# A change to a kernel

A Trainium2 kernel in raw Bass. Each change is traced through the code before it is run; then its result is given, and at the end why.

## The inputs

From the reference program:

~~~python
D_MODEL = 1024
BATCH = 1
SEQ = 1024
DEPTH = 2
N_MIXERS = 3
NORM_EPS = 1e-6
ROPE_THETA = 10000.0
RET_HEADS = 4
RET_QK_DIM = D_MODEL // RET_HEADS
RET_V_DIM = 2 * D_MODEL // RET_HEADS
RET_CHUNK = 128
LRU_WIDTH = -(-(4 * D_MODEL // 3) // 256) * 256
LRU_BLOCKS = 8
LRU_BLOCK_W = LRU_WIDTH // LRU_BLOCKS
LRU_C = 8.0
CONV_WIDTH = 4
SWA_HEAD_DIM = 64
SWA_Q_HEADS = D_MODEL // SWA_HEAD_DIM
SWA_KV_HEADS = 4
SWA_GROUP = SWA_Q_HEADS // SWA_KV_HEADS
SWA_WINDOW = 128
SWA_BLOCK = 128
FFN_HIDDEN = -(-(8 * D_MODEL // 3) // 256) * 256
N_RET = len(range(0, DEPTH, N_MIXERS))
N_LRU = len(range(1, DEPTH, N_MIXERS))
N_SWA = len(range(2, DEPTH, N_MIXERS))
kernel_name = 'hybrid_retention_rglru_swa_sink_decoder'
~~~

The reference program's inputs, by name, type and shape:

~~~text
x: float32 [1, 1024, 1024]
positions: int32 [1, 1024]
mix_norm: float32 [2, 1024]
ffn_norm: float32 [2, 1024]
final_norm: float32 [1024]
ret_w_in: float32 [1, 1024, 6144]
ret_w_out: float32 [1, 2048, 1024]
lru_w_in: float32 [1, 1024, 3072]
lru_conv_w: float32 [1, 4, 1536]
lru_conv_b: float32 [1, 1536]
lru_w_r: float32 [1, 8, 192, 192]
lru_b_r: float32 [1, 8, 192]
lru_w_i: float32 [1, 8, 192, 192]
lru_b_i: float32 [1, 8, 192]
lru_lambda: float32 [1, 1536]
lru_w_out: float32 [1, 1536, 1024]
swa_w_qkv: float32 [0, 1024, 1536]
swa_b_qkv: float32 [0, 1536]
swa_sinks: float32 [0, 16]
swa_w_out: float32 [0, 1024, 1024]
swa_b_out: float32 [0, 1024]
ffn_w_gu: float32 [2, 1024, 5632]
ffn_w_down: float32 [2, 2816, 1024]
~~~

## The kernel

This version passes the check below. Parts that the changes do not touch are left out, as marked.

~~~python
from contextlib import ExitStack
import concourse.bass as bass
from concourse import mybir
from concourse.alu_op_type import AluOpType as ALU
ACT = mybir.ActivationFunctionType
AX_X = mybir.AxisListType.X
F32 = mybir.dt.float32
F32R = mybir.dt.float32r
I32 = mybir.dt.int32
P = 128
D = 1024
S = 1024
KT = D // P
SB = S // P
BANK = 512
EPS = 1e-6
HEADS = 4
DK = D // HEADS
DV = 2 * D // HEADS
LRU = 1536
BLOCK_W = LRU // 8
GT = 3
GROUPS = LRU // (GT * P)
FFN = 2816
CT = 2
CHUNKS = FFN // (CT * P)
RING = 3
# ... lines 28 to 36 left out
NORM_JOBS = 16
JB_NORM = [0]
JB_RET = NORM_JOBS
JB_NORM.append(JB_RET + HEADS * HEAD_JOBS)
JB_FFN = [JB_NORM[1] + NORM_JOBS]
JB_NORM.append(JB_FFN[0] + CHUNKS * CHUNK_JOBS)
JB_LRU = JB_NORM[2] + NORM_JOBS
L_FIRST, L_TURN, L_LAST = 24, 40, 16
# ... lines 45 to 56 stand in the diff
        self.sem, self.base, self.n, self.turn, self.per = sem, 0, 0, None, 0
    def loop(self, turn, per):
        self.turn, self.per, self.start = turn, per, self.n
    def end(self, turns):
        assert self.n - self.start == self.per, (self.n - self.start, self.per)
        self.n = self.start + self.per * turns
        self.turn = None
    def up(self, ins):
        self.n += 1
        ins.then_inc(self.sem, 1)
# ... lines 67 to 69 left out
def build(nc, x, positions, mix_norm, ffn_norm, final_norm, ret_w_in, ret_w_out, lru_w_in, lru_conv_w,
# ... lines 71 to 73 left out
    with ctx:
        def sb(name, cols, dt=F32, stack=ctx):
            return stack.enter_context(nc.sbuf_tensor(name, [P, cols], dt))
        def sem(name):
            return ctx.enter_context(nc.semaphore(name))
        X = sb("residual", SB * D)
        h_hi, h_lo = sb("h_hi", KT * S, F32R), sb("h_lo", KT * S, F32R)
        raw = sb("w_raw", RING * 512)
        w_hi, w_lo = sb("w_hi", RING * 512, F32R), sb("w_lo", RING * 512, F32R)
        T = sb("tmp", 3 * 512)
        R3 = sb("gate_buf", 8 * 512)
        dk = sb("decay_sb", 520)
# ... lines 86 to 92 stand in the diff
        with ExitStack() as one:
            wri_hi, wri_lo = sb("wri_hi", 2304, F32R, one), sb("wri_lo", 2304, F32R, one)
            uc, wri_raw = sb("uc", 3072, F32, one), sb("wri_raw", 1152, F32, one)
        with ExitStack() as one:
            scr = sb("scratch", 9216, F32, one)
        with ExitStack() as one:
            pos = sb("pos", 1024, I32, one)
            turns_i = sb("turns_i", 1024, I32, one)
        b_hi, b_lo = sb("b_hi", SCORE_COLS, F32R), sb("b_lo", SCORE_COLS, F32R)
        assert SCORE_COLS == 4608
        ps = ctx.enter_context(nc.psum_tensor("ps", [P, 8 * BANK], F32))
# ... lines 104 to 109 stand in the diff
            return R3[:, i * 512:(i + n) * 512]
        spare = [xn[:, c:c + 512] for c in (GT * S, GT * S + 512, 4096 + GT * S)]
        r_buf = (t(0), r3(6), dk[:, 0:512], spare[0])
        i_buf = (t(1), spare[1], spare[2])
        s_buf = (r3(7), t(2))
        x_in = [sem(f"x_in{i}") for i in range(SB)]
        vec_in, pos_in, fn_in = sem("vec_in"), sem("pos_in"), sem("fn_in")
        raw_in = [sem(f"raw_in{i}") for i in range(RING)]
        w_rounded, w_ready, w_begun = sem("w_rounded"), sem("w_ready"), sem("w_begun")
# ... lines 119 to 126 stand in the diff
        s_rounded, s_ready = sem("s_rounded"), sem("s_ready")
        g_sig = sem("g_sig")
        v_rounded = sem("v_rounded")
        o_sq, o_var, o_root, o_ready = sem("o_sq"), sem("o_var"), sem("o_root"), sem("o_ready")
        ot_rounded = sem("ot_rounded")
        f_sig, f_rounded, f_ready = sem("f_sig"), sem("f_rounded"), sem("f_ready")
        lam_e, lam_sp = sem("lam_e"), sem("lam_sp")
        wri_in, wri_zero, wri_round, wri_ready = (
            sem("wri_in"), sem("wri_zero"), sem("wri_round"), sem("wri_ready"))
        u_rounded, u_ready = sem("u_rounded"), sem("u_ready")
        gelu_done, gc_ready = sem("gelu_done"), sem("gc_ready")
        r_sig, i_sig, r_tanh, a_exp, t_root = (
            sem("r_sig"), sem("i_sig"), sem("r_tanh"), sem("a_exp"), sem("t_root"))
        l_scan, y_out, y_rounded, y_ready = (
            sem("l_scan"), sem("y_out"), sem("y_rounded"), sem("y_ready"))
        out_ready, out_done = sem("out_ready"), sem("out_done")
# ... lines 143 to 148 stand in the diff
                               (C_CONV, 48, lru_conv_w[0].rearrange("j (k p) -> (j k) p", p=P)),
                               (C_CONVB, 12, lru_conv_b[0].rearrange("(k p) -> k p", p=P)),
                               (C_BR, 12, lru_b_r[0].rearrange("b c -> (b c)").rearrange("(k p) -> k p", p=P)),
                               (C_BI, 12, lru_b_i[0].rearrange("b c -> (b c)").rearrange("(k p) -> k p", p=P)),
                               (C_LAM, 12, lru_lambda[0].rearrange("(k p) -> k p", p=P))):
# ... lines 154 to 161 stand in the diff
                dst = raw[:, slot * 512:(slot + 1) * 512]
                if len(src.shape) == 3:
                    dst = dst.rearrange("p (k n) -> p k n", k=4)
                sp.dma_start(dst, src).then_inc(raw_in[slot], 16)
            def rows(w, kh, col):
# ... lines 167 to 169 left out
            def head(h, first):
                for j in range(HEAD_UNITS):
                    if j < 8:
                        tile, kh = j // 2, j % 2
                        src = rows(ret_w_in[0], kh, (tile // 2) * D + h * DK + (tile % 2) * P)
                    elif j < 24:
                        k = (j - 8) % 8
                        off = (2 * D + HEADS * DV) if j < 16 else 2 * D
                        src = ret_w_in[0][k * P:(k + 1) * P, bass.ds(off + h * DV, DV)]
                    else:
                        nh, k = (j - 24) // 4, (j - 24) % 4
                        src = ret_w_out[0][bass.ds(h * DV + k * P, P), nh * 512:(nh + 1) * 512]
                    load(j % RING, src, None if first and j < RING else
                         last(h * HEAD_UNITS + j, j, not first))
# ... lines 184 to 186 left out
            def ffn(layer):
                def chunk(c, restart):
                    for j in range(CHUNK_UNITS):
                        if j < 8:
                            tile, up, kh = j // 4, (j // 2) % 2, j % 2
                            src = rows(ffn_w_gu[layer], kh, up * FFN + c * (CT * P) + tile * P)
                        else:
                            nh, k = (j - 8) // 2, j % 2
                            src = ffn_w_down[layer][bass.ds(c * (CT * P) + k * P, P), nh * 512:(nh + 1) * 512]
                        load(j % RING, src, last(UB_FFN[layer] + c * CHUNK_UNITS + j, j, restart))
# ... lines 197 to 200 left out
            def gates(g, w, n, behind=None):
                sp.wait_ge(wri_ready, n)
                sp.wait_ge(wri_zero, 1)
# ... lines 204 to 208 left out
                for dst, src in pieces:
                    if behind is not None and dst is pieces[-1][0]:
                        sp.wait_ge(w_ready, behind)
                    sp.dma_start(dst, src).then_inc(wri_in, 16)
            def into(g, gate, u0, waited=False):
                for j in range(6):
                    tile, kh = j // 2, j % 2
                    src = rows(lru_w_in[0], kh, (0 if gate else LRU) + g * (GT * P) + tile * P)
                    load(j % RING, src, None if waited and j == 0 else last(u0 + j, j, False))
# ... lines 218 to 226 left out
            with sp.Fori(1, GROUPS) as g:
                u0 = UB_LRU + g * 18 - 6
                into(g, False, u0)
                gates(g, lru_w_r, 2 * g, last(u0 + 6, 0, False))
                into(g, True, u0 + 6, waited=True)
# ... lines 232 to 235 left out
            sp.wait_ge(psum_free, JB_NORM[3])
            sp.dma_start(scr[:, 0:D], final_norm.rearrange("(a n) -> a n", a=1).to_broadcast([P, D]))\
              .then_inc(fn_in, 16)
            for s in range(SB):
                sp.wait_ge(out_ready, s + 1)
                sp.dma_start(out[0, s * P:(s + 1) * P, :], xn[:, s * D:(s + 1) * D]).then_inc(out_done, 16)
            sp.wait_ge(out_done, 16 * SB)
        @block.gpsimd
        def _(pool):
            nc.gpsimd.memset(ident[:], 0.0).then_inc(ident_ready, 1)
# ... lines 246 to 250 left out
            def split(slot, loads, u, used):
# ... lines 252 to 256 left out
                nc.gpsimd.tensor_copy(w_hi[:, cut], raw[:, cut]).then_inc(w_rounded, 1)
                pool.wait_ge(w_rounded, u + 1)
                nc.gpsimd.tensor_tensor(w_lo[:, cut], raw[:, cut], w_hi[:, cut].bitcast(F32),
                                        ALU.subtract).then_inc(w_ready, 1)
            def head(h, first):
                for j in range(HEAD_UNITS):
                    u, slot = h * HEAD_UNITS + j, j % RING
                    used = None if first and j < RING else u if j < 2 else u - 1
                    split(slot, 16 * (h * (11 if slot < 2 else 10) + j // RING + 1), u, used)
# ... lines 266 to 268 left out
            landed = [HEADS * (11 if slot < 2 else 10) for slot in range(RING)]
            def units(n, u0, before, restart=False):
                for j in range(n):
                    split(j % RING, 16 * (before[j % RING] + j // RING + 1), u0 + j,
                          u0 + j - (0 if restart and j < 2 else 1))
            def ffn(layer, landed):
                def chunk(c, restart):
                    units(CHUNK_UNITS, UB_FFN[layer] + c * CHUNK_UNITS, [c * 4 + n for n in landed], restart)
                chunk(0, layer == 0)
                with pool.Fori(1, CHUNKS) as c:
# ... lines 279 to 285 stand in the diff
                touch(wri_raw[:, 0:1])
                cut = slice(at * 1152, (at + 1) * 1152)
                nc.gpsimd.tensor_copy(wri_hi[:, cut], wri_raw[:]).then_inc(wri_round, 1)
                pool.wait_ge(wri_round, n + 1)
                nc.gpsimd.tensor_tensor(wri_lo[:, cut], wri_raw[:], wri_hi[:, cut].bitcast(F32),
                                        ALU.subtract).then_inc(wri_ready, 1)
            units(6, UB_LRU, landed)
            gates(0, 0, 0)
            units(6, UB_LRU + 6, [n + 2 for n in landed])
            gates(0, 1, 1)
            with pool.Fori(1, GROUPS) as g:
                u0 = UB_LRU + g * 18 - 6
                now = [n + g * 6 - 2 for n in landed]
                units(6, u0, now)
                pool.wait_ge(psum_full, JB_LRU + L_FIRST + (g - 1) * L_TURN + 1)
# ... lines 301 to 307 left out
        def _(pe):
            def free(e):
                pe.wait_ge(psum_free, e - 7)
            def three(o, l_hi, l_lo, r_hi, r_lo, start, stop, begins=False):
                m = nc.tensor.matmul(o, l_hi, r_hi, start=start, stop=False)
                if begins:
                    m.then_inc(w_begun, 1)
                nc.tensor.matmul(o, l_hi, r_lo, start=False, stop=False)
                return nc.tensor.matmul(o, l_lo, r_hi, start=False, stop=stop)
            def rows_unit(j, u, kh, banks):
                pe.wait_ge(w_ready, u + 1)
                for kk in range(4):
                    w = slice((j % RING) * 512 + kk * P, (j % RING) * 512 + (kk + 1) * P)
                    for hf in range(2):
# ... lines 322 to 324 left out
                        if kh == 1 and kk == 3:
                            m.then_inc(psum_full, 1)
            def cols_unit(j, u, k, nk, l_hi, l_lo, at, e0, base, ready=None):
                pe.wait_ge(w_ready, u + 1)
                w = slice((j % RING) * 512, (j % RING + 1) * 512)
                for s in range(SB):
                    if k == 0:
                        free(base + e0 + s)
                    if ready is not None:
                        pe.wait_ge(ready[0], ready[1](s))
                    c = at + s * P
                    m = three(bank(e0 + s), l_hi[:, c:c + P], l_lo[:, c:c + P], w_hi[:, w], w_lo[:, w],
# ... lines 337 to 373 stand in the diff
                    if i == 0:
                        pe.wait_ge(qk_ready, h * 8 + 8)
                    free(base + J_S + i)
                    for d in range(2):
                        kc, qc = (2 + d) * S + c * P, d * S + q
                        m = three(bank(J_S + i, 0, n), a_hi[:, kc:kc + P], a_lo[:, kc:kc + P],
                                  a_hi[:, qc:qc + n], a_lo[:, qc:qc + n], d == 0, d == 1)
                    m.then_inc(psum_full, 1)
                for k in range(KT):
                    cols_unit(16 + k, ub + 16 + k, k, KT, h_hi, h_lo, k * S, J_V, base)
                pe.wait_ge(s_ready, h * 16 + 16)
                for s in range(SB):
                    free(base + J_O + s)
                    pe.wait_ge(psum_free, base + J_V + s + 1)
# ... lines 388 to 393 left out
                    m.then_inc(psum_full, 1)
                for s in range(SB):
                    free(base + J_T + s)
                    pe.wait_ge(o_ready, h * 8 + s + 1)
                    for d in range(4):
                        m = nc.tensor.transpose(bank(J_T + s, d * P, P),
                                                R3[:, s * 512 + d * P:s * 512 + (d + 1) * P], ident[:])
                    m.then_inc(psum_full, 1)
                for nh in range(2):
                    for k in range(4):
# ... lines 404 to 428 stand in the diff
                    for tile in range(GT):
                        for m_i in range(2):
                            e = e0 + (hf * GT + tile) * 2 + m_i
                            free(base + e)
                            if hf == 0 and m_i == 0 and tile < 2:
                                pe.wait_ge(u_ready, 3 * g + 2 + tile)
                            for kt in MEETS[tile]:
                                w = slice(m_i * 1152 + kt * 384 + tile * P, m_i * 1152 + kt * 384 + (tile + 1) * P)
                                r = slice(kt * S + hf * 512, kt * S + (hf + 1) * 512)
                                m = three(bank(e), wri_hi[:, w], wri_lo[:, w], u_hi[:, r], u_lo[:, r],
                                          kt == MEETS[tile][0], kt == MEETS[tile][-1])
                            m.then_inc(psum_full, 1)
            def lru_outof(g, u0, base, e0, nh, y_hi, y_lo):
                for k in range(GT):
                    j = nh * 3 + k
# ... lines 444 to 450 stand in the diff
                base, u0 = JB_LRU + L_FIRST + (g - 1) * L_TURN, UB_LRU + g * 18 - 6
                lru_into(u0, base, 0)
                lru_into(u0 + 6, base, 6)
                for nh in range(2):
                    lru_outof(g - 1, u0 + 12, base, L_OUT + 8 * nh, nh, a_hi, a_lo)
                lru_gates(g, base, L_RI, a_hi, a_lo)
            base, u0 = JB_LRU + L_FIRST + (GROUPS - 2) * L_TURN, UB_LRU + (GROUPS - 1) * 18 - 6
            lru_into(u0, base, 0)
            lru_into(u0 + 6, base, 6)
            lru_outof(GROUPS - 2, u0 + 12, base, L_OUT, 0, a_hi, a_lo)
            lru_gates(GROUPS - 1, base, L_RI_LAST, h_hi, h_lo)
# ... lines 462 to 507 stand in the diff
                nc.scalar.activation(scr[:, (4 + i) * S:(5 + i) * S], scr[:, (2 + i) * S:(3 + i) * S],
                                     ACT.Sin).then_inc(table_out, 1)
                act.wait_ge(table_out, i + 1)
                act.dma_start(rope_dram[i], scr[:, (4 + i) * S:(5 + i) * S]).then_inc(rope_saved, 16)
            act.wait_ge(lam_e, 1)
            nc.scalar.activation(small[:, 12:24], small[:, 0:12], ACT.Exp).then_inc(lam_sp, 1)
            act.wait_ge(rope_saved, 32)
            with act.Fori(0, HEADS) as h:
                base = JB_RET + h * HEAD_JOBS
                act.wait_ge(psum_full, base)
                act.dma_start(R3[:, 0:S], rope_dram[1]).then_inc(rope_in, 16)
                act.dma_start(R3[:, S:2 * S], rope_dram[0]).then_inc(rope_in, 16)
# ... lines 520 to 526 left out
                for s in range(SB):
# ... lines 528 to 530 left out
                    if s >= 3:
                        act.wait_ge(psum_free, base + J_G + s - 2)
                    nc.scalar.activation(t(s % 3), bank(J_G + s), ACT.Sigmoid).then_inc(g_sig, 1)
                for i, (c, q, n) in enumerate(SCORES):
                    act.wait_ge(psum_free, base + J_S + i + 1)
                    nc.scalar.activation(b_hi[:, SCORE_AT[i]:SCORE_AT[i] + n], T[:, (i % 3) * 512:(i % 3) * 512 + n],
                                         ACT.Copy).then_inc(s_rounded, 1)
                for s in range(SB):
                    full(base + J_V + s)
                    nc.scalar.activation(a_hi[:, s * 512:(s + 1) * 512], bank(J_V + s), ACT.Copy)\
                        .then_inc(v_rounded, 1)
                act.wait_ge(s_ready, h * 16 + 16)
                load_sqrt()
                for s in range(SB):
                    full(base + J_O + s)
                    if s >= 3:
                        act.wait_ge(o_sq, h * 8 + s - 2)
# ... lines 548 to 554 stand in the diff
                                         bank(J_T + s).rearrange("p (d n) -> p d n", d=4), ACT.Copy)\
                        .then_inc(ot_rounded, 1)
            def ffn(layer):
                with act.Fori(0, CHUNKS) as c:
                    base, n = JB_FFN[layer] + c * CHUNK_JOBS, (layer * CHUNKS + c) * 4
                    def rounded(i):
                        act.wait_ge(psum_free, base + 2 * i + 2)
                        at = (i // 2) * S + (i % 2) * 512
                        nc.scalar.activation(a_hi[:, at:at + 512], r3(4 + i), ACT.Copy).then_inc(f_rounded, 1)
                    for tile in range(CT):
                        for hf in range(2):
                            i = tile * 2 + hf
                            act.wait_ge(psum_full, base + 4 * tile + hf + 1)
                            nc.scalar.activation(r3(i), bank(4 * tile + 2 * hf), ACT.Sigmoid).then_inc(f_sig, 1)
# ... lines 569 to 580 left out
            def u_round(g, base, u_hi, begun=None, full_to=None):
                for tile in range(GT):
                    if begun is not None and tile < 2:
                        act.wait_ge(w_begun, begun + tile)
                    elif full_to is not None:
                        act.wait_ge(psum_full, full_to)
                    act.wait_ge(psum_free, base + 2 * tile + 2)
                    nc.scalar.activation(u_hi[:, tile * S:(tile + 1) * S], uc[:, tile * S:(tile + 1) * S],
                                         ACT.Copy).then_inc(u_rounded, 1)
            def gate_chain(g, base, e0, y_hi):
                def gates(i):
# ... lines 592 to 595 left out
                    nc.scalar.activation(r_buf[i % 4], bank(e0 + 2 * i), ACT.Sigmoid,
                                         bias=gc_gate[:, 15 + tile:16 + tile]).then_inc(r_sig, 1)
                    full(base + e0 + 2 * i + 1)
                    if i >= 3:
                        act.wait_ge(psum_free, base + e0 + 2 * i - 4)
                    nc.scalar.activation(i_buf[i % 3], bank(e0 + 2 * i + 1), ACT.Sigmoid,
                                         bias=gc_gate[:, 18 + tile:19 + tile]).then_inc(i_sig, 1)
                def tanh_exp(items):
                    for i in items:
# ... lines 605 to 607 left out
                        nc.scalar.activation(s_buf[i % 2], r_buf[i % 4], ACT.Tanh,
                                             scale=gc_gate[:, 21 + i % GT:22 + i % GT]).then_inc(r_tanh, 1)
                    for i in items:
                        act.wait_ge(r_tanh, 6 * g + i + 1)
                        nc.scalar.activation(r_buf[i % 4], r_buf[i % 4], ACT.Exp,
                                             scale=gc_gate[:, i % GT:i % GT + 1]).then_inc(a_exp, 1)
                def roots(items):
                    for i in items:
                        nc.scalar.activation(s_buf[i % 2], s_buf[i % 2], ACT.Sqrt).then_inc(t_root, 1)
                def y_round(items):
                    for i in items:
                        act.wait_ge(y_out, 6 * g + i + 1)
                        act.wait_ge(psum_full, base + e0 + (6 if i < GT else 12))
# ... lines 621 to 641 left out
            gate_chain(0, JB_LRU, 12, a_hi)
            with act.Fori(1, GROUPS - 1) as g:
                base = JB_LRU + L_FIRST + (g - 1) * L_TURN
                gelu(g, base, 6)
                u_round(g, base, a_hi, UB_LRU + g * 18 - 6 + 12 + GT + 2, base + L_RI)
                gate_chain(g, base, L_RI, a_hi)
            base = JB_LRU + L_FIRST + (GROUPS - 2) * L_TURN
            gelu(GROUPS - 1, base, 6)
            u_round(GROUPS - 1, base, h_hi, None, base + L_OUT)
# ... lines 651 to 664 stand in the diff
            def link(ins):
                step.up(ins)
                dve.wait_ge(dve_step, step.now())
# ... lines 668 to 692 stand in the diff
            dve.wait_ge(pos_in, 32)
            ang, tmp, rs, rc = (scr[:, i * S:(i + 1) * S] for i in (6, 7, 2, 3))
            link(nc.vector.tensor_copy(tmp, pos[:]))
            link(TS(ang, tmp, invf[:], None, ALU.mult))
            parts = (6.28125, 0.00193500518798828125, 3.01991598196e-07)
            for unit in (4096.0, 1.0):
                link(TS(tmp, ang, 1.0 / (6.283185307179586 * unit), None, ALU.mult))
                link(nc.vector.tensor_copy(turns_i[:], tmp))
                link(nc.vector.tensor_copy(tmp, turns_i[:]))
                for part in parts:
                    link(STT(ang, tmp, -part * unit, ang, ALU.mult, ALU.add))
            TS(rs, ang, 3.1415925, -3.1415925, ALU.min, ALU.max).then_inc(table_arg, 1)
            dve.wait_ge(table_arg, 1)
            link(STT(rc, rs, -1.0, rs, ALU.mult, ALU.max))
            TS(rc, rc, -1.0, 1.5707963267948966, ALU.mult, ALU.add).then_inc(table_arg, 1)
            lam = cols[:, C_LAM:C_LAM + 12]
            link(TS(small[:, 24:36], lam, -1.0, None, ALU.mult))
            TT(small[:, 0:12], lam, small[:, 24:36], ALU.min).then_inc(lam_e, 1)
# ... lines 711 to 725 left out
            def add(e, le, s, nh):
                c = slice(s * D + nh * 512, s * D + (nh + 1) * 512)
                full(e)
                TT(X[:, c], bank(le), X[:, c], ALU.add).then_inc(psum_free, 1)
            with dve.Fori(0, HEADS) as h:
# ... lines 731 to 733 left out
                for pair in range(2):
# ... lines 735 to 737 left out
                    dve.wait_ge(psum_full, e + 2)
                    TT(ac[0], bank(b), cs[0], ALU.mult)
                    TT(as_[0], bank(b), sn[0], ALU.mult).then_inc(psum_free, 1)
                    TT(ac[1], bank(b + 2), cs[1], ALU.mult)
                    TT(as_[1], bank(b + 2), sn[1], ALU.mult)
                    dve.wait_ge(psum_full, e + 4)
                    TT(bs[0], bank(b + 1), sn[0], ALU.mult)
                    TT(bc[0], bank(b + 1), cs[0], ALU.mult).then_inc(psum_free, 1)
                    TT(bs[1], bank(b + 3), sn[1], ALU.mult).then_inc(psum_free, 1)
                    dve.wait_ge(psum_free, e + 3)
                    TT(ac[0], ac[0], bs[0], ALU.subtract).then_inc(rope_out, 1)
                    dve.wait_ge(rope_out, n + 1)
                    TT(bc[1], bank(b + 3), cs[1], ALU.mult).then_inc(psum_free, 1)
                    TT(as_[0], bc[0], as_[0], ALU.add).then_inc(rope_out, 1)
                    TT(ac[1], ac[1], bs[1], ALU.subtract).then_inc(rope_out, 1)
                    dve.wait_ge(psum_free, e + 4)
                    TT(as_[1], bc[1], as_[1], ALU.add).then_inc(rope_out, 1)
# ... lines 755 to 761 left out
                for s in range(SB):
                    dve.wait_ge(g_sig, h * 8 + s + 1)
                    i = TT(r3(s), bank(J_G + s), t(s % 3), ALU.mult)
                    i.then_inc(psum_free, 1)
                dve.wait_ge(decay_in, h * 16 + 16)
                for i in range(len(SCORES) + 1):
                    if i < len(SCORES):
# ... lines 769 to 771 left out
                        else:
                            dve.wait_ge(psum_free, base + J_S)
# ... lines 774 to 779 left out
                        k.then_inc(psum_free, 1)
                    if i:
                        n, a = SCORES[i - 1][2], SCORE_AT[i - 1]
                        dve.wait_ge(s_rounded, h * 16 + i)
                        TT(b_lo[:, a:a + n], T[:, ((i - 1) % 3) * 512:((i - 1) % 3) * 512 + n],
                           b_hi[:, a:a + n].bitcast(F32), ALU.subtract).then_inc(s_ready, 1)
                for s in range(SB):
                    dve.wait_ge(v_rounded, h * 8 + s + 1)
                    c = slice(s * 512, (s + 1) * 512)
                    i = TT(a_lo[:, c], bank(J_V + s), a_hi[:, c].bitcast(F32), ALU.subtract)
                    i.then_inc(psum_free, 1)
                for s in range(SB):
# ... lines 792 to 798 stand in the diff
                for s in range(SB):
                    TS(r3(s), r3(s), rstd[:, s:s + 1], None, ALU.mult).then_inc(o_ready, 1)
                for s in range(SB):
                    dve.wait_ge(ot_rounded, h * 8 + s + 1)
                    cut = (slice(None), slice(None), slice(s * P, (s + 1) * P))
                    i = TT(b_lo[:, 0:4096].rearrange("p (d n) -> p d n", d=4)[cut],
                           bank(J_T + s).rearrange("p (d n) -> p d n", d=4),
                           b_hi[:, 0:4096].rearrange("p (d n) -> p d n", d=4)[cut].bitcast(F32), ALU.subtract)
                    i.then_inc(psum_free, 1)
# ... lines 808 to 811 left out
            def ffn(layer):
                with dve.Fori(0, CHUNKS) as c:
                    base, n = JB_FFN[layer] + c * CHUNK_JOBS, (layer * CHUNKS + c) * 4
                    for tile in range(CT):
                        for hf in range(2):
# ... lines 817 to 819 left out
                            k.then_inc(psum_free, 1)
                            dve.wait_ge(psum_free, base + 4 * tile + 2 * hf + 1)
                            full(base + 4 * tile + 2 + hf)
                            k = TT(r3(4 + i), r3(4 + i), bank(4 * tile + 2 * hf + 1), ALU.mult)
                            k.then_inc(psum_free, 1)
# ... lines 825 to 839 left out
            def conv(g, base, e0):
                link(take(gc_conv, g))
                for tile in range(GT):
# ... lines 843 to 852 left out
                    i.then_inc(psum_free, 2)
            def gelu_seen(g, e0):
                for tile in range(GT):
                    dve.wait_ge(gelu_done, 3 * g + tile + 1)
                    nc.vector.memset(small[:, 64 + tile:65 + tile], 0.0).then_inc(psum_free, 2)
            def u_split(g, u_hi, u_lo, tiles=range(GT)):
                for tile in tiles:
                    c = slice(tile * S, (tile + 1) * S)
                    dve.wait_ge(u_rounded, 3 * g + tile + 1)
                    TT(u_lo[:, c], uc[:, c], u_hi[:, c].bitcast(F32), ALU.subtract).then_inc(u_ready, 1)
            def gate_chain(g, y_hi, y_lo, meanwhile=None):
                def cut(i):
                    return slice(i % GT * S + i // GT * 512, i % GT * S + i // GT * 512 + 512)
                def gated(items):
                    for i in items:
                        dve.wait_ge(i_sig, 6 * g + i + 1)
                        TT(uc[:, cut(i)], uc[:, cut(i)], i_buf[i % 3], ALU.mult).then_inc(psum_free, 2)
                def scans(items):
                    first = step.now()
# ... lines 872 to 875 left out
                    for j, i in enumerate(items):
                        dve.wait_ge(dve_step, first + j + 1)
                        step.up(TT(uc[:, cut(i)], uc[:, cut(i)], s_buf[i % 2], ALU.mult))
                    for j, i in enumerate(items):
                        dve.wait_ge(dve_step, first + j + 3)
# ... lines 881 to 885 left out
                    for j, i in enumerate(items):
                        dve.wait_ge(l_scan, 6 * g + i + 1)
                        TT(R3[:, cut(i)], uc[:, cut(i)], R3[:, cut(i)], ALU.mult).then_inc(y_out, 1)
# ... lines 889 to 894 left out
                TS(gc_gate[:, 0:3], gc_gate[:, 21:24], -2.0, None, ALU.mult).then_inc(gc_ready, 1)
# ... lines 896 to 929 left out
            for s in range(SB):
                add(base + L_OUT + s, L_OUT + s, s, 0)
            def second_half_out():
                for s in range(SB):
                    add(base + L_RI_LAST + 12 + s, L_RI_LAST + 12 + s, s, 1)
            gate_chain(GROUPS - 1, h_hi, h_lo, second_half_out)
            for nh in range(2):
                for s in range(SB):
                    add(base + L_TURN + nh * 8 + s, nh * 8 + s, s, nh)
            norm(3)
# ... lines 940 to 950 stand in the diff
                    STT(xn[:, s * D:(s + 1) * D], X[:, s * D:(s + 1) * D], rstd[:, s:s + 1], fn,
                        ALU.mult, ALU.mult).then_inc(out_ready, 1)
INS = ["x", "positions", "mix_norm", "ffn_norm", "final_norm", "ret_w_in", "ret_w_out", "lru_w_in",
       "lru_conv_w", "lru_conv_b", "lru_w_r", "lru_b_r", "lru_w_i", "lru_b_i", "lru_lambda", "lru_w_out",
       "ffn_w_gu", "ffn_w_down"]
def constants():
    import numpy as np
    freq = np.float32(10000.0) ** (-np.arange(P, dtype=np.float32) * np.float32(2.0) / np.float32(DK))
    log_gamma = np.log1p(-(2.0 ** (-5.0 - np.arange(HEADS, dtype=np.float64))))
# ... lines 960 to 964 left out
def kernel(**inputs):
# ... lines 966 to 971 left out
    for name, a in {**given, **constants()}.items():
        arrays[f"in_{name}"] = a
        args.append(nc.dram_tensor(f"in_{name}", a.shape, mybir.dt.from_np(a.dtype), kind="ExternalInput").ap())
# ... lines 975 to 978 left out
~~~

## The check

Each version is built for the chip and then run in the instruction-level simulator with its race detector on. The run must end, and the outputs must be finite and agree with the reference within bounds. A version can fail by a data race, a semaphore race, a deadlock, NaN or inf, wrong values, a read of memory that it has not written, or a refusal by the build. The simulator fills memory that was never written with NaN and refuses most reads of bytes that still belong to an earlier tile.

## Change 1, to the kernel above

~~~diff
--- before.py
+++ after.py
@@ -45,12 +45,14 @@
 JB_NORM.append(JB_LRU + L_FIRST + (GROUPS - 1) * L_TURN + L_LAST)
 JB_FFN.append(JB_NORM[3] + NORM_JOBS)
 JOBS = JB_FFN[1] + CHUNKS * CHUNK_JOBS
+JB_NORM.append(JOBS)
 L_OUT, L_RI, L_RI_LAST = 12, 28, 20
 HEAD_UNITS, CHUNK_UNITS = 32, 12
 UB_FFN = [HEADS * HEAD_UNITS]
 UB_LRU = UB_FFN[0] + CHUNKS * CHUNK_UNITS
 UB_FFN.append(UB_LRU + GROUPS * 18)
 UNITS = UB_FFN[1] + CHUNKS * CHUNK_UNITS
+FIRST, FIRST_LRU = (0, 2), (0, 1)
 C_MIX, C_FFN, C_CONV, C_CONVB, C_BR, C_BI, C_LAM = 0, 16, 32, 80, 92, 104, 116
 class Tally:
     def __init__(self, sem):
@@ -86,7 +88,8 @@
         ident = sb("ident", P)
         cols = sb("cols", P)
         gc_conv, gc_gate = sb("gc_conv", 24), sb("gc_gate", 24)
-        ssq, rstd, invf, small = sb("ssq", 8), sb("rstd", 8), sb("invf", 1), sb("small", 72)
+        ssq, rstd, invf, small = sb("ssq", 16), sb("rstd", 8), sb("invf", 1), sb("small", 72)
+        eps = small[:, 70:71]
         with ExitStack() as one:
             xn = sb("xn", SB * D, F32, one)
         a_hi, a_lo = sb("a_hi", 4096, F32R), sb("a_lo", 4096, F32R)
@@ -104,6 +107,9 @@
         rope_dram = nc.dram_tensor("rope_tables", (2, P, S), F32, kind="Internal").ap()
         def bank(e, a=0, n=BANK):
             return ps[:, (e % 8) * BANK + a:(e % 8) * BANK + a + n]
+        def nbank(n, i):
+            b = [b for b in range(8) if b not in (FIRST_LRU if n == 2 else FIRST)][i % 6]
+            return ps[:, b * BANK:(b + 1) * BANK]
         def t(i):
             return T[:, i * 512:(i + 1) * 512]
         def r3(i, n=1):
@@ -119,8 +125,9 @@
         ident_ready, vec_T, cols_ready = sem("ident_ready"), sem("vec_T"), sem("cols_ready")
         psum_full, psum_free = sem("psum_full"), sem("psum_free")
         dve_step, act_step = sem("dve_step"), sem("act_step")
-        n_sq, n_var, n_root, xn_ready, h_rounded = (
-            sem("n_sq"), sem("n_var"), sem("n_root"), sem("xn_ready"), sem("h_rounded"))
+        n_sq, n_sq_dve, n_var, n_root, n_rstd = (
+            sem("n_sq"), sem("n_sq_dve"), sem("n_var"), sem("n_root"), sem("n_rstd"))
+        xn_dve, xn_act, h_rounded = sem("xn_dve"), sem("xn_act"), sem("h_rounded")
         table_arg, table_out, rope_saved = sem("table_arg"), sem("table_out"), sem("rope_saved")
         rope_in, decay_in = sem("rope_in"), sem("decay_in")
         rope_out, qk_rounded, qk_ready = sem("rope_out"), sem("qk_rounded"), sem("qk_ready")
@@ -143,6 +150,8 @@
         block = ctx.enter_context(nc.Block())
         @block.sync
         def _(sp):
+            for s in range(SB):
+                sp.dma_start(X[:, s * D:(s + 1) * D], x[0, s * P:(s + 1) * P, :]).then_inc(x_in[s], 16)
             vec = scr[:, 8 * 1024:8 * 1024 + P]
             for at, n, src in ((C_MIX, 16, mix_norm.rearrange("l (k p) -> (l k) p", p=P)),
                                (C_FFN, 16, ffn_norm.rearrange("l (k p) -> (l k) p", p=P)),
@@ -154,8 +163,6 @@
                 sp.dma_start(vec[at:at + n, :], src).then_inc(vec_in, 16)
             sp.dma_start(pos[:], positions.to_broadcast([P, S])).then_inc(pos_in, 16)
             sp.dma_start(invf[:], inv_freq).then_inc(pos_in, 16)
-            for s in range(SB):
-                sp.dma_start(X[:, s * D:(s + 1) * D], x[0, s * P:(s + 1) * P, :]).then_inc(x_in[s], 16)
             def load(slot, src, ready):
                 if ready is not None:
                     sp.wait_ge(w_ready, ready)
@@ -279,7 +286,7 @@
                     chunk(c, False)
             ffn(0, landed)
             landed = [n + 4 * CHUNKS for n in landed]
-            pool.wait_ge(psum_full, JB_LRU)
+            pool.wait_ge(psum_full, JB_NORM[2])
             nc.gpsimd.memset(wri_raw[:], 0.0).then_inc(wri_zero, 1)
             def gates(g, n, at):
                 pool.wait_ge(wri_in, 64 * (n + 1))
@@ -337,37 +344,57 @@
                               k == 0, k == nk - 1, s == 0)
                     if k == nk - 1:
                         m.then_inc(psum_full, 1)
-            def tile_rows(j, u, base, banks, wait, norm=None):
+            def tile_rows(j, u, base, banks, wait):
                 free(base + wait)
-                if norm is not None:
-                    pe.wait_ge(psum_free, JB_NORM[norm] + 8)
                 rows_unit(j, u, 0, banks)
-                if norm is not None:
-                    pe.wait_ge(psum_free, JB_NORM[norm] + 16)
                 rows_unit(j + 1, u + 1, 1, banks)
-            def norm(n):
-                for k in range(KT):
+            def norm_and_tile(n, u0, banks):
+                e0 = JB_NORM[n]
+                def transposes(k):
                     for hf in range(2):
-                        e = JB_NORM[n] + 2 * k + hf
-                        if e >= 8:
-                            free(e)
+                        i = 2 * k + hf
+                        if n and i == 0:
+                            pe.wait_ge(psum_free, e0)
+                        if i >= 6:
+                            pe.wait_ge(psum_free, e0 + i - 5)
                         for s in range(4):
-                            if k == 0:
-                                pe.wait_ge(xn_ready, 8 * n + hf * 4 + s + 1)
+                            if k in (0, 4):
+                                if hf == 0:
+                                    pe.wait_ge(xn_dve, 8 * n + k + s + 1)
+                                else:
+                                    pe.wait_ge(xn_act, 8 * n + k + s + 1)
                             c = (hf * 4 + s) * D + k * P
-                            m = nc.tensor.transpose(bank(e, s * P, P), xn[:, c:c + P], ident[:])
+                            m = nc.tensor.transpose(nbank(n, i)[:, s * P:(s + 1) * P], xn[:, c:c + P], ident[:])
                         m.then_inc(psum_full, 1)
+                def products(k):
+                    pe.wait_ge(psum_free, e0 + 2 * k + 2)
+                    if k % 4 == 0:
+                        pe.wait_ge(w_ready, u0 + k // 4 + 1)
+                    w = slice(k * P, (k + 1) * P)
+                    for hf in range(2):
+                        r = slice(k * S + hf * 512, k * S + (hf + 1) * 512)
+                        m = three(bank(banks[hf]), w_hi[:, w], w_lo[:, w], h_hi[:, r], h_lo[:, r],
+                                  k == 0, k == KT - 1, k % 4 == 0 and hf == 0)
+                        if k == KT - 1:
+                            m.then_inc(psum_full, 1)
+                for k in range(KT + 2):
+                    if k < KT:
+                        transposes(k)
+                    if k >= 2:
+                        products(k - 2)
             pe.wait_ge(vec_in, 16 * 7)
             pe.wait_ge(ident_ready, 2)
             nc.tensor.transpose(ps[:, 7 * BANK:7 * BANK + P], scr[:, 8 * 1024:8 * 1024 + P],
                                 ident[:]).then_inc(vec_T, 1)
             pe.wait_ge(cols_ready, 1)
-            norm(0)
-            with pe.Fori(0, HEADS) as h:
+            def head(h, first):
                 base, ub = JB_RET + h * HEAD_JOBS, h * HEAD_UNITS
                 for tile in range(4):
                     b = 4 * (tile // 2) + tile % 2
-                    tile_rows(2 * tile, ub + 2 * tile, base, (b, b + 2), b + 2, 0 if tile == 0 else None)
+                    if first and tile == 0:
+                        norm_and_tile(0, ub, FIRST)
+                    else:
+                        tile_rows(2 * tile, ub + 2 * tile, base, (b, b + 2), b + 2)
                 for k in range(KT):
                     cols_unit(8 + k, ub + 8 + k, k, KT, h_hi, h_lo, k * S, J_G, base)
                 for i, (c, q, n) in enumerate(SCORES):
@@ -404,25 +431,35 @@
                         j = 24 + nh * 4 + k
                         cols_unit(j, ub + j, k, 4, b_hi, b_lo, k * S, J_W + nh * 8, base,
                                   (psum_free, lambda s: base + J_T + s + 1) if nh == 0 and k == 0 else None)
+            head(0, True)
+            with pe.Fori(1, HEADS) as h:
+                head(h, False)
             def ffn(layer):
-                with pe.Fori(0, CHUNKS) as c:
+                def chunk(c, first):
                     base, ub = JB_FFN[layer] + c * CHUNK_JOBS, UB_FFN[layer] + c * CHUNK_UNITS
                     for i in range(4):
                         b = 4 * (i // 2) + i % 2
-                        tile_rows(2 * i, ub + 2 * i, base, (b, b + 2), b + 2, 2 * layer + 1 if i == 0 else None)
+                        if first and i == 0:
+                            norm_and_tile(2 * layer + 1, ub, FIRST)
+                        else:
+                            tile_rows(2 * i, ub + 2 * i, base, (b, b + 2), b + 2)
                     for nh in range(2):
                         for k in range(CT):
                             if nh == 0:
                                 pe.wait_ge(f_ready, (layer * CHUNKS + c) * 4 + 2 * k + 2)
                             j = 8 + nh * 2 + k
                             cols_unit(j, ub + j, k, CT, a_hi, a_lo, k * S, 8 + nh * 8, base)
-            norm(1)
+                chunk(0, True)
+                with pe.Fori(1, CHUNKS) as c:
+                    chunk(c, False)
             ffn(0)
-            norm(2)
-            def lru_into(u0, base, e0):
+            def lru_into(u0, base, e0, first=False):
                 for tile in range(GT):
                     e = e0 + 2 * tile
-                    tile_rows(2 * tile, u0 + 2 * tile, base, (e, e + 1), e + 1, 2 if e == 0 else None)
+                    if first and tile == 0:
+                        norm_and_tile(2, u0, FIRST_LRU)
+                    else:
+                        tile_rows(2 * tile, u0 + 2 * tile, base, (e, e + 1), e + 1)
             def lru_gates(g, base, e0, u_hi, u_lo):
                 pe.wait_ge(wri_ready, 2 * g + 2)
                 for hf in range(2):
@@ -444,7 +481,7 @@
                     if nh == 0:
                         pe.wait_ge(y_ready, g * 6 + k + 4)
                     cols_unit(j, u0 + j, k, GT, y_hi, y_lo, k * S, e0, base)
-            lru_into(UB_LRU, JB_LRU, 0)
+            lru_into(UB_LRU, JB_LRU, 0, True)
             lru_into(UB_LRU + 6, JB_LRU, 6)
             lru_gates(0, JB_LRU, 12, a_hi, a_lo)
             with pe.Fori(1, GROUPS - 1) as g:
@@ -462,46 +499,55 @@
             lru_outof(GROUPS - 2, u0 + 12, base, L_RI_LAST + 12, 1, a_hi, a_lo)
             for nh in range(2):
                 lru_outof(GROUPS - 1, u0 + 18, base + L_TURN, 8 * nh, nh, h_hi, h_lo)
-            norm(3)
             ffn(1)
         @block.scalar
         def _(act):
             def full(e):
                 act.wait_ge(psum_full, e + 1)
-            def square_rows(s, n):
-                junk = s % 4 * D
-                nc.scalar.activation(R3[:, junk:junk + D], X[:, s * D:(s + 1) * D], ACT.Square,
-                                     accum_out=ssq[:, s:s + 1]).then_inc(n_sq, 1)
-            def block_ready(n, e, s):
-                act.wait_ge(psum_free, e - 7 + s)
-                if s >= 4:
-                    act.wait_ge(n_sq, 8 * n + s - 3)
+            def square_rows(s, half):
+                c = s * D + half * 512
+                nc.scalar.activation(R3[:, s * 512:(s + 1) * 512], X[:, c:c + 512], ACT.Square,
+                                     accum_out=ssq[:, half * 8 + s:half * 8 + s + 1]).then_inc(n_sq, 1)
             def load_sqrt():
                 nc.scalar.activation(small[:, 71:72], ident[:, 0:1], ACT.Sqrt)
-            def norm(n):
+            def stats(n):
                 if n:
                     load_sqrt()
+                    for s in range(SB):
+                        act.wait_ge(psum_free, JB_NORM[n] - 15 + s)
+                        square_rows(s, 0)
                 for hf in range(2):
                     for s in range(hf * 4, hf * 4 + 4):
                         if n == 0:
                             act.wait_ge(x_in[s], 16)
-                            if s >= 4:
-                                act.wait_ge(n_sq, s - 3)
+                            square_rows(s, 0)
                         else:
-                            block_ready(n, JB_NORM[n], s)
-                        square_rows(s, n)
+                            act.wait_ge(psum_free, JB_NORM[n] - 7 + s)
+                            act.wait_ge(n_sq, 16 * n - 8 + s + 1)
+                            square_rows(s, 1)
                     act.wait_ge(n_var, 2 * n + hf + 1)
                     nc.scalar.activation(rstd[:, hf * 4:hf * 4 + 4], ssq[:, hf * 4:hf * 4 + 4],
-                                         ACT.Sqrt).then_inc(n_root, 1)
+                                         ACT.Sqrt, bias=eps, scale=1.0 / D).then_inc(n_root, 1)
+            def norm(n):
+                stats(n)
+                def scaled(half):
+                    for s in range(4, SB):
+                        c = s * D + half * 512
+                        nc.scalar.activation(xn[:, c:c + 512], X[:, c:c + 512], ACT.Copy,
+                                             scale=rstd[:, s:s + 1]).then_inc(xn_act, 1)
+                act.wait_ge(n_rstd, 2 * n + 2)
+                scaled(0)
                 if n == 0:
                     act.wait_ge(cols_ready, 1)
                 for k in range(KT):
                     for hf in range(2):
-                        e = JB_NORM[n] + 2 * k + hf
-                        full(e)
+                        i = 2 * k + hf
+                        full(JB_NORM[n] + i)
                         g = (C_MIX + (n // 2) * 8 if n % 2 == 0 else C_FFN + (n // 2) * 8) + k
-                        nc.scalar.activation(h_hi[:, k * S + hf * 512:k * S + (hf + 1) * 512], bank(e),
+                        nc.scalar.activation(h_hi[:, k * S + hf * 512:k * S + (hf + 1) * 512], nbank(n, i),
                                              ACT.Copy, scale=cols[:, g:g + 1]).then_inc(h_rounded, 1)
+                    if k == 0:
+                        scaled(1)
             norm(0)
             for i in range(2):
                 act.wait_ge(table_arg, i + 1)
@@ -548,7 +594,7 @@
                     nc.scalar.activation(t(s % 3), bank(J_O + s), ACT.Square,
                                          accum_out=ssq[:, s:s + 1]).then_inc(o_sq, 1)
                 act.wait_ge(o_var, h + 1)
-                nc.scalar.activation(rstd[:], ssq[:], ACT.Sqrt).then_inc(o_root, 1)
+                nc.scalar.activation(rstd[:], ssq[:, 0:SB], ACT.Sqrt).then_inc(o_root, 1)
                 for s in range(SB):
                     full(base + J_T + s)
                     nc.scalar.activation(b_hi[:, 0:4096].rearrange("p (d n) -> p d n", d=4)[:, :, s * P:(s + 1) * P],
@@ -651,14 +697,7 @@
             gate_chain(GROUPS - 1, base, L_RI_LAST, h_hi)
             norm(3)
             ffn(1)
-            load_sqrt()
-            for hf in range(2):
-                for s in range(hf * 4, hf * 4 + 4):
-                    block_ready(4, JOBS, s)
-                    square_rows(s, 4)
-                act.wait_ge(n_var, 8 + hf + 1)
-                nc.scalar.activation(rstd[:, hf * 4:hf * 4 + 4], ssq[:, hf * 4:hf * 4 + 4],
-                                     ACT.Sqrt).then_inc(n_root, 1)
+            stats(4)
         @block.vector
         def _(dve):
             step = Tally(dve_step)
@@ -668,25 +707,40 @@
             def full(e):
                 dve.wait_ge(psum_full, e + 1)
             TT, TS, STT = nc.vector.tensor_tensor, nc.vector.tensor_scalar, nc.vector.scalar_tensor_tensor
+            def inverse_root(n, hf):
+                q = slice(hf * 4, hf * 4 + 4)
+                dve.wait_ge(n_sq, 16 * n + hf * 4 + 4)
+                if n == 0:
+                    dve.wait_ge(n_sq_dve, hf * 4 + 4)
+                TT(ssq[:, q], ssq[:, q], ssq[:, 8 + hf * 4:12 + hf * 4], ALU.add).then_inc(n_var, 1)
+                dve.wait_ge(n_root, 2 * n + hf + 1)
+                nc.vector.reciprocal(rstd[:, q], rstd[:, q]).then_inc(n_rstd, 1)
             def norm(n):
-                for hf in range(2):
-                    q = slice(hf * 4, hf * 4 + 4)
-                    dve.wait_ge(n_sq, 8 * n + hf * 4 + 4)
-                    TS(ssq[:, q], ssq[:, q], 1.0 / D, EPS, ALU.mult, ALU.add).then_inc(n_var, 1)
-                    dve.wait_ge(n_root, 2 * n + hf + 1)
-                    link(nc.vector.reciprocal(rstd[:, q], rstd[:, q]))
-                    for s in range(hf * 4, hf * 4 + 4):
-                        TS(xn[:, s * D:(s + 1) * D], X[:, s * D:(s + 1) * D], rstd[:, s:s + 1], None,
-                           ALU.mult).then_inc(xn_ready, 1)
+                def scaled(half):
+                    for s in range(4):
+                        c = s * D + half * 512
+                        TS(xn[:, c:c + 512], X[:, c:c + 512], rstd[:, s:s + 1], None, ALU.mult)\
+                            .then_inc(xn_dve, 1)
+                inverse_root(n, 0)
+                dve.wait_ge(n_rstd, 2 * n + 1)
+                scaled(0)
+                inverse_root(n, 1)
                 for k in range(KT):
                     for hf in range(2):
-                        e = JB_NORM[n] + 2 * k + hf
+                        i = 2 * k + hf
                         g = (C_MIX + (n // 2) * 8 if n % 2 == 0 else C_FFN + (n // 2) * 8) + k
                         c = slice(k * S + hf * 512, k * S + (hf + 1) * 512)
-                        dve.wait_ge(h_rounded, 16 * n + 2 * k + hf + 1)
-                        i = STT(h_lo[:, c], bank(e), cols[:, g:g + 1], h_hi[:, c].bitcast(F32),
-                                ALU.mult, ALU.subtract)
-                        i.then_inc(psum_free, 1)
+                        dve.wait_ge(h_rounded, 16 * n + i + 1)
+                        STT(h_lo[:, c], nbank(n, i), cols[:, g:g + 1], h_hi[:, c].bitcast(F32),
+                            ALU.mult, ALU.subtract).then_inc(psum_free, 1)
+                    if k == 0:
+                        scaled(1)
+            link(nc.vector.memset(eps, EPS))
+            for s in range(SB):
+                dve.wait_ge(x_in[s], 16)
+                c = s * D + 512
+                STT(scr[:, 2048 + s * 512:2048 + (s + 1) * 512], X[:, c:c + 512], 1.0, X[:, c:c + 512],
+                    ALU.mult, ALU.mult, accum_out=ssq[:, 8 + s:9 + s]).then_inc(n_sq_dve, 1)
             dve.wait_ge(vec_T, 1)
             nc.vector.tensor_copy(cols[:], ps[:, 7 * BANK:7 * BANK + P]).then_inc(cols_ready, 1)
             norm(0)
@@ -792,7 +846,7 @@
                     dve.wait_ge(o_sq, h * 8 + s + 1)
                     i = TT(r3(s), bank(J_O + s), r3(s), ALU.mult)
                     i.then_inc(psum_free, 1)
-                TS(ssq[:], ssq[:], 1.0 / DV, EPS, ALU.mult, ALU.add).then_inc(o_var, 1)
+                TS(ssq[:, 0:SB], ssq[:, 0:SB], 1.0 / DV, EPS, ALU.mult, ALU.add).then_inc(o_var, 1)
                 dve.wait_ge(psum_free, base + J_T)
                 dve.wait_ge(o_root, h + 1)
                 link(nc.vector.reciprocal(rstd[:], rstd[:]))
@@ -940,11 +994,8 @@
             ffn(1)
             fn = scr[:, 0:D]
             for hf in range(2):
-                q = slice(hf * 4, hf * 4 + 4)
-                dve.wait_ge(n_sq, 8 * 4 + hf * 4 + 4)
-                TS(ssq[:, q], ssq[:, q], 1.0 / D, EPS, ALU.mult, ALU.add).then_inc(n_var, 1)
-                dve.wait_ge(n_root, 8 + hf + 1)
-                link(nc.vector.reciprocal(rstd[:, q], rstd[:, q]))
+                inverse_root(4, hf)
+                dve.wait_ge(n_rstd, 8 + hf + 1)
                 if hf == 0:
                     dve.wait_ge(fn_in, 16)
                 for s in range(hf * 4, hf * 4 + 4):
~~~

### Trace

1. The hunks, in order.
   - Constants: `JB_NORM[4] = JOBS`, `FIRST=(0,2)`, `FIRST_LRU=(0,1)`.
   - Allocation: `ssq` grows from 8 to 16 columns; `eps` is `small[:,70:71]`.
   - `nbank` picks the six banks outside the pair.
   - Semaphores: `n_sq_dve`, `n_rstd`, `xn_dve` and `xn_act` come in; `xn_ready` goes.
   - SP: the `x` loads go first.
   - Pool: the wait before `memset(wri_raw)` drops from `JB_LRU` to `JB_NORM[2]`.
   - PE: `norm_and_tile` interleaves transposes with the first tile's products; first head and chunk are peeled.
   - ACT: half-row squares, Sqrt with bias and scale, half of the `xn` scaling.
   - DVE: `inverse_root`, half of the scaling, squares of the second halves for norm 0.
   - Retention and final norm: `ssq[:,0:SB]`, `inverse_root(4, hf)`, `stats(4)`.

2. Space. Columns: X 8192, h 16384, raw 1536, w 3072, T 1536, R3 4096, dk 520, ident and cols 256, gc 48, ssq/rstd/invf/small 16+8+1+72=97, a 8192, b 9216. The sum is 53145 columns, 212580 bytes. The Trainium skill's SBUF page gives about 208 KiB usable, 212992 bytes. Padding `invf` to 32 bytes gives 212608. It fits, narrowly.

3. Aliases. The closed stacks put `xn` over `a_hi`+`a_lo`, and `scr` over `b_hi`+`b_lo`; `pos` and `turns_i` are `scr` columns 0..2047. The new DVE junk is `scr[2048+512s]`, so 2048..6143. `vec` is 8192..8319. No overlap. `rs` and `rc` reuse 2048..4095 later on DVE, after `wait_ge(n_sq_dve, 8)`.

4. Does `n_sq` count correctly? Norm 0 gives 8 from ACT; each later norm gives 16. Before norm 1 it is 8. Half 0 brings 16, and half 1 of block s waits for 16-8+s+1=9+s, exactly the half-0 square that wrote the same R3 slot. DVE waits 20 and 24: all of half 0 plus four or eight of half 1. Norm 2 starts at 24 and waits 25+s; norm 4 starts at 56 and waits 57+s, then 68 and 72. For norm 0 DVE waits 4 and 8, and 4 and 8 on `n_sq_dve`. All agree.

5. Early half-0 squares wait `JB_NORM[n]-15+s`. The last 16 jobs are nh=0 then nh=1, s=0..7, so that value means nh=0, s was added to X. Is R3 free by then? After retention, nh=0 jobs come after J_T was consumed. After an FFN chunk, the down product waited for `f_ready` up to four. After LRU, the last product waited for `y_ready` to 6g+6. R3's readers are finished in each case. Half 1 waits `JB_NORM[n]-7+s`, the nh=1 add.

6. `ssq` and `rstd`. At hf=0 DVE adds columns 0..3 and 8..11 while ACT writes 12..15: disjoint. ACT's Sqrt waits `n_var` 2n+hf+1; the reciprocal waits `n_root`; readers wait `n_rstd` 2n+1 or 2n+2, including DVE itself. Norm 4 uses 9 and 10. `sqrt(ssq/D + eps)` equals the former expression. `eps` is written under `link` before any `n_var`. The visible uses of `small` are 0..35, 64..66 and 71; uses in omitted lines are not visible.

7. Can ACT write `xn` rows 4..7 (a_lo) while PE reads it? ACT waits `n_rstd >= 2n+2`, produced by DVE after its last `add`, which waited for the last `psum_full`. So all down-projection matmuls are complete. DVE's rows 0..3 follow the same adds in DVE order. X rows 0..3 are covered by the `n_sq` wait through ACT's `psum_free` waits.

8. PE, trips. For n != 2 `nbank` gives 1,3,4,5,6,7; for n=2 it gives 2..7. i=0 waits `psum_free >= e0` for n>0. i=6 waits e0+1, meaning job 0 was freed; i=15 waits e0+10, job 9, the same bank. Norm 0 at i=5 uses bank 7, whose vector transpose was drained before `cols_ready`. At k=0, hf=0 wants `xn_dve` 8n+s+1 and hf=1 wants `xn_act` the same; at k=4 they want 8n+5+s. Columns 512 and up are first touched at k=4, matching `scaled(1)`.

9. Does `scaled(1)` lock up? ACT does it after full(e0) and full(e0+1), DVE after two splits. PE transposes k=0..3 need only half 0; i=6 needs job 0, i=7 job 1. products(0) needs e0+2. No step needs k=4's data before `scaled(1)` is reachable.

10. Products go to banks 0,2 (or 0,1), apart from all norm banks. The Trainium skill's PSUM page says that `first_mm` clears only its own bank's bits, so interleaved transposes leave the open sums alone. Each product waits e0+2k+2, both `h_lo` splits, themselves after `h_rounded`. The last needs e0+16. The two product increments follow all 16 transpose increments, becoming jobs base and base+1. Next tiles use banks 1,3 (or 2,3), freed at e0+16, already awaited.

11. Weights. Columns k*P for k=0..3 are slot 0, for 4..7 slot 1; `w_ready` u0+1 and u0+2 match. `w_begun` rises once per unit, at k=0 and k=4. Pool's unit u0+1 after a restart waits for `w_begun` u0+1, which unit u0's first product gives without needing u0+1's weights. Unit u0+3 waits u0+2, after slot 0's last use.

12. Pool at norm 2. With the old `JB_LRU` wait, pool could not convert UB_LRU while PE needed it between transposes. `JB_NORM[2]` is reached when ffn(0)'s products finish. `wri_raw` is aliased columns 7680..8831, last used by retention's `b_lo`. Safe and live.

13. Does the moved order of SP's loads matter? DVE squares all eight blocks before `vec_T`; neither the x loads nor the vector loads depend on it. `scalar_tensor_tensor` with `accum_out` uses SBUF fp32 operands starting in the same quadrant. The Trainium skill does not say which reduction this accumulator applies; a sum is what the line needs.

14. Forecast: no ordering, count or capacity fault appears. The riskiest access is ACT's write of `xn` rows 4..7 over `a_lo`, closed by `act.wait_ge(n_rstd, 2 * n + 2)`. Residual doubt rests on the STT accumulator, the narrow space margin and omitted uses of `small`. The version is expected to pass.

Verdict before the run: it passes the check (chance of passing: 84 in 100).

### Result

The version passed the check.

## Why change 1 passed

A near version deadlocked:

~~~text
DeadlockException: Deadlock detected!
simulate(): machine quiescent with 64 timeline(s) still parked — deadlock:
  core 0 I-10287: parked on SemWait { wait: SyncWait { sync_type: semaphore, id: 131, ant_name: Some("h_rounded"), wait_mode: sem_ge_imm, wait_value: Some(39), wait_reg: None }, receive_overhead_ns: 7 }
  core 0 I-1690: parked on SemWait { wait: SyncWait { sync_type: semaphore, id: 120, ant_name: Some("psum_full"), wait_mode: sem_ge_imm, wait_value: Some(600), wait_reg: None }, receive_overhead_ns: 35 }
[cut]
~~~

From that version to this one:

~~~diff
--- before.py
+++ after.py
@@ -287,5 +287,5 @@
             ffn(0, landed)
             landed = [n + 4 * CHUNKS for n in landed]
-            pool.wait_ge(psum_full, JB_LRU)
+            pool.wait_ge(psum_full, JB_NORM[2])
             nc.gpsimd.memset(wri_raw[:], 0.0).then_inc(wri_zero, 1)
             def gates(g, n, at):
~~~

The place most easily broken is the Pool queue ahead of norm 2. `norm_and_tile` now runs `products(0)` at k=2, after transposes i=0 to 5 only, and `products(0)` needs `w_ready` at `UB_LRU + 1`. Pool produces that in `units(6, UB_LRU, landed)`, which follows the memset of `wri_raw` in program order. The line `pool.wait_ge(psum_full, JB_NORM[2])` is met when ffn(0)'s last products have completed, before any norm-2 transpose.

The near version waits for `JB_LRU`, 16 jobs later. Its message fits: one timeline waits for `psum_full` 600, which is `JB_LRU`, likely Pool. Another waits for `h_rounded` 39, which is `16 * n + i + 1` with n=2 and i=6, likely DVE. PE had done i=0 to 5, so `psum_full` stood at 590, and `products(0)` lacked its weights. Transpose i=6 comes behind that product, so 600 could not be reached. PE's own wait is in the cut part. The deciding rule, that a queue must not wait for increments behind work needing its own later output, comes from the code.

The earlier memset is sound: `wri_raw` overlies `b_lo`, last read by retention's output products, which end long before 584.

The trace in hindsight. The forecast was right. Step 12 decided it: it named the old `JB_LRU` wait as what would keep Pool from converting `UB_LRU` while PE needed it between transposes, which the near run confirms. Steps 8, 9 and 11 supply the rest: the transpose order, the products' needs and the `w_begun` counts. One remark in step 6 is false but harmless: at hf=0 ACT does not write `ssq` columns 12..15 while DVE adds, because in norms 1 to 4 it first waits for the `n_var` that this add raises, and in norm 0 DVE itself writes those columns earlier. The other steps hold. The waits inside `split` in step 11 rest on left-out lines, as does the remaining use of `small` in step 6. The pass settles the three doubts of step 14: in the simulator the `accum_out` of the `scalar_tensor_tensor` gives the needed sum and the unprinted uses of `small` do no harm in that run, and the build shows that the space suffices. It settles nothing about the chip.

To carry over. When products are moved in between the transposes of a norm, check every other queue's wait ahead of the weights those products need: its count must be reachable before the first product that needs those weights.
